# A change to a kernel

A Trainium2 kernel in raw Bass. Each change is traced through the code before it is run; then its result is given, and at the end why.

## The inputs

From the reference program:

~~~python
D_MODEL = 1024
BATCH = 1
SEQ = 256
DEPTH = 2
N_MIXERS = 4
EPS = 1e-6
Q_BLOCK = 128
CHUNK = 128
MLA_HEADS = 8
MLA_NOPE = 128
MLA_ROPE = 64
MLA_V = 128
MLA_Q_LORA = 384
MLA_KV_LORA = 256
ROPE_THETA = 10000.0
DIFF_HEADS = 8
DIFF_HD = D_MODEL // (2 * DIFF_HEADS)
MLSTM_HEADS = 8
MLSTM_QK = D_MODEL // 2 // MLSTM_HEADS
MLSTM_V = D_MODEL // MLSTM_HEADS
RET_HEADS = D_MODEL // 256
RET_QK = 256
RET_V = 2 * D_MODEL // RET_HEADS
FFN_HIDDEN = 2816
CONV_W = 3
DEPTH_2 = 1
HEAD_DIM = 64
MOBA_HEADS = 8
MOBA_BLOCK = 256
MOBA_TOPK = 3
DSA_HEADS = 8
DSA_MAX_TOPK = 256
IDX_HEADS = 8
IDX_DIM = 64
N_GROUPS = 4
EXPERTS_PER_GROUP = 8
N_EXPERTS = N_GROUPS * EXPERTS_PER_GROUP
EXPERT_TOPK = 2
EXPERT_FF = 512
DISPATCH_BLOCK = 256
Q_CHUNK = 128
RMS_EPS = 1e-6
NEG = -1e30
MOBA_WIDTH = MOBA_HEADS * HEAD_DIM
DSA_WIDTH = DSA_HEADS * HEAD_DIM
IDX_SCALE = (IDX_HEADS * IDX_DIM) ** -0.5
IN_COLS = sum(IN_SIZES)
SPLIT_POINTS = tuple(int(v) for v in np.cumsum(IN_SIZES)[:-1])
def setup_inputs(seed=0):
    out = dict(first_inputs(seed))
    for name, value in second_inputs(seed + 1).items():
        if name != "x":
            out[name + "_2"] = value
    return out
def setup_inputs(seed=0):
    import zlib
    import numpy as np
    out = dict(_drawn_inputs(seed))
    spreads = {}
    factors = {'ffn_conv_b': 3.262,
     'diff_subln_g': 3.859,
     'g_mix_2': 4.96,
     'g_ffn_2': 4.033,
     'b_group_2': 8.0,
     'b_expert_2': 8.0,
     'g_final_2': 2.836}
    for name, (base, spread) in spreads.items():
        noise = np.random.default_rng([zlib.crc32(name.encode()), seed]).standard_normal(out[name].shape)
        drawn = base * np.exp(spread * noise) if base else spread * noise
        out[name] = __import__('jax').numpy.asarray(drawn.astype(out[name].dtype))
    for name, factor in factors.items():
        out[name] = (out[name] * factor).astype(out[name].dtype)
    return out
~~~

## The kernel

This version passes the check below. Parts that the changes do not touch are left out, as marked.

~~~python
from contextlib import ExitStack
import numpy as np
import concourse.bass as bass
from concourse import mybir
F32 = mybir.dt.float32
F32R = mybir.dt.float32r
I32 = mybir.dt.int32
ALU = mybir.AluOpType
ACT = mybir.ActivationFunctionType
AX = mybir.AxisListType.X
P = 128
S = 256
NT = S // P
D = 1024
KT = D // P
EPS = 1e-6
NEG = -1e30
QL, KVL = 384, 256
MH, MN, MR = 8, 128, 64
MLA_SCALE = float(MN + MR) ** -0.5
DH = 8
HD = 64
HD_SCALE = float(HD) ** -0.5
F = 2816
FT = F // P
FM = FT // 2
LAM_INIT = 0.8 - 0.6 * float(np.exp(-0.3))
TOPK = min(256, S // 4)
IDX_SCALE = float(8 * 64) ** -0.5
NE, EF = 32, 512
NG, EPG = 4, 8
CAP = 64
ROUNDS = S // CAP
NP = NE // 2
PIECE = 2048
RING = 6
PARTS = 3
SLOT = 4096
SLOTS = 6
C_ID, C_TRI, C_ONE, C_IOTA = 0, 128, 256, 384
C_DIST = 448
C_CAUS = C_DIST + NT * S
C_COS = C_CAUS + NT * S
C_SIN = C_COS + NT * HD
C_END = C_SIN + NT * HD
def constants():
# ... lines 47 to 54 left out
    for t in range(NT):
# ... lines 56 to 59 left out
        c[:, C_COS + t * HD:C_COS + (t + 1) * HD] = np.tile(np.cos(ang), 2)
# ... lines 61 to 63 left out
STAGES = {"mla_att": (MH, 1, 0), "diff_att": (DH, 2, 4), "moba_att": (8, 1, 4), "dsa_att": (8, 1, 4)}
# ... lines 65 to 109 left out
def build(nc, A, cst, out):
    G, W = plan()
    ctx = ExitStack()
    with ctx:
        def sb(name, shape, dt=F32):
            return ctx.enter_context(nc.sbuf_tensor(name, shape, dt))
        def sem(name):
            return ctx.enter_context(nc.semaphore(name))
        bank = [ctx.enter_context(nc.psum_tensor(f"bank{b}", [P, 512], F32)) for b in range(8)]
        with nc.sbuf_tensor("raw", [P, RING, PIECE], F32) as raw, \
                nc.sbuf_tensor("high", [P, PARTS, PIECE], F32R) as high, \
                nc.sbuf_tensor("low", [P, PARTS, PIECE], F32R) as low:
            pass
        ring = sb("ring", [P, SLOTS, SLOT])
        cs = sb("cs", [P, C_END])
        prow = sb("prow", [P, 5, P])
        subT = sb("subT", [P, 1])
        convT = sb("convT", [P, 2, 4, 2, FT])
        gpre, gpost = sb("gpre", [P, D]), sb("gpost", [P, D])
        wr = sb("wr", [P, KT, NG + NE])
        br = sb("br", [P, NG + NE])
        lamp = sb("lamp", [P, 4, HD])
        h = sb("h", [P, NT, D])
        xn = sb("xn", [P, NT, D])
        xh, xl = sb("xh", [P, KT, S], F32R), sb("xl", [P, KT, S], F32R)
        hh, hl = sb("hh", [P, 4, S], F32R), sb("hl", [P, 4, S], F32R)
        st = sb("st", [P, 64])
        att = sb("att", [P, 4, 2, 2, 2])
        room = sb("room", [P, 11648])
        def view(at, n):
            return room[:, at:at + n]
        def r3(ap, **k):
            return ap.rearrange("p (a b) -> p a b", **k)
        qT, kT = r3(view(0, 2048), b=S), r3(view(2048, 2048), b=S)
        vtok = r3(view(4096, 2048), b=D)
        otok = r3(view(6144, 2048), b=D)
        sc_sb = view(8192, 2048).rearrange("p (c j t k) -> p c j t k", c=2, j=2, t=NT)
        rt = r3(view(8192, 1024), b=512)
        qrT = r3(view(9216, 1024), b=S)
        rr = r3(view(10240, 1024), b=512)
        pT = view(10240, 1024).rearrange("p (c k q) -> p c k q", c=2, k=NT)
        krT = view(11264, 256)
        scratch = view(11520, 128)
        pr_sb = xn[:, :, :].rearrange("p a (b c) -> p (a b) c", c=NT * S)
        def prob(hd, j, maps, t, k0=0, n=S):
            return pr_sb[:, (maps * hd + j) % 4, t * S + k0:t * S + k0 + n]
# ... lines 156 to 162 left out
        relu = r3(view(6144, 1024), b=NT * S)
        score = sb("score", [P, NT, S])
        selm = r3(prow[:, 0:4, :].rearrange("p a b -> p (a b)"), b=S)
        work = [score[:, :, :], selm]
# ... lines 167 to 181 left out
        xT = r3(view(8192, 2048), b=S)
        flag = sb("flag", [P, 1], I32)
        wi, top8 = sb("wi", [P, NT, 8]), sb("top8", [P, NT, 8])
        ss_o, rs_o = sb("ss_o", [P, 16]), sb("rs_o", [P, 16])
        w8 = rb[:, 0:8]
        r_top = [rb[:, 8 + 2 * n:10 + 2 * n] for n in range(5)]
# ... lines 188 to 190 left out
        r_sel = r3(rb[:, 112:128], b=EPG)
        r_prod = rb[:, 128:192].rearrange("p (t g e) -> p t g e", t=NT, g=NG)
        bank_full = [sem(f"bank_full{b}") for b in range(8)]
        bank_moved = [sem(f"bank_moved{b}") for b in range(8)]
        arrived = [[sem(f"arrived{c}_{a}") for a in range(2)] for c in range(SLOTS)]
        halves_used = sem("halves_used")
        piece_here = [sem(f"piece_here{b}") for b in range(RING)]
        high_ready, low_ready, pieces_used = sem("high_ready"), sem("low_ready"), sem("pieces_used")
        x_high = sem("x_high")
        gpre_here, gpost_here = sem("gpre_here"), sem("gpost_here")
        s_const, s_tables, s_rows, s_x, s_gains, s_mla = (
            sem(n) for n in ("s_const", "s_tables", "s_rows", "s_x", "s_gains", "s_mla"))
        vec = sem("vec")
        h_ready, h_squares = sem("h_ready"), sem("h_squares")
        xn_ready = sem("xn_ready")
        down_squares, down_ready = sem("down_squares"), sem("down_ready")
        roped = sem("roped")
        post_squares = sem("post_squares")
        neg_max, exped, probs = sem("neg_max"), sem("exped"), sem("probs")
        o_ready, scored, mixed_ready = sem("o_ready"), sem("scored"), sem("mixed_ready")
        lam_dots, lam_exps = sem("lam_dots"), sem("lam_exps")
        up_full, centre, conv_done = sem("up_full"), sem("centre"), sem("conv_done")
        conv_step, g_squared, g_inner, tanhed, g_half, hid_high, hid_ready = (
            sem(n) for n in ("conv_step", "g_squared", "g_inner", "tanhed", "g_half", "hid_high", "hid_ready"))
        params_set, ffn_full = sem("params_set"), sem("ffn_full")
        logits_max, logits_exp, mask_ready, flag_ready = (
            sem(n) for n in ("logits_max", "logits_exp", "mask_ready", "flag_ready"))
        sel_ready, selg_ready, xg_full, xg_ready, h1_full, h3_full, silu_ready, hidden_ready = (
            sem(n) for n in ("sel_ready", "selg_ready", "xg_full", "xg_ready", "h1_full", "h3_full",
                             "silu_ready", "hidden_ready"))
        hidT_full, hidT_ready, sgT_full, sgT_ready, y_full, y_ready, pos_step, moe_full = (
            sem(n) for n in ("hidT_full", "hidT_ready", "sgT_full", "sgT_ready", "y_full", "y_ready",
                             "pos_step", "moe_full"))
        zeros_ready = sem("zeros_ready")
        out_ready, stored = sem("out_ready"), sem("stored")
        def full(eng, g):
            eng.wait_ge(bank_full[g % 8], g // 8 + 1)
        def moved(eng, g):
            eng.wait_ge(bank_moved[g % 8], g // 8 + 1)
        def slot(c, k, n):
            return ring[:, c, 0:k * n].rearrange("p (k n) -> p k n", k=k)
        def parts(p, k, n):
            return [x[:, p % PARTS, 0:k * n].rearrange("p (k n) -> p k n", k=k) for x in (high, low)]
# ... lines 234 to 241 left out
        WIDTH = [PIECE] * W["end"]
# ... lines 243 to 245 left out
        TILES = [(t, 0) for t in range(NT)]
        TILE_HALVES = [(t, q) for t in range(NT) for q in range(2)]
        HALVES = [(t, q) for q in range(2) for t in range(NT)]
        block = ctx.enter_context(nc.Block())
        @block.sync
        def _(sp):
            def load(p, moves, turn=0):
                if p >= RING:
                    sp.wait_ge(low_ready, p - RING + 1 + RING * turn)
                for dst, src in moves:
                    sp.dma_start(dst, src).then_inc(piece_here[p % RING], 16)
            def weights(p, w, pieces):
                w = w.rearrange("(k p) n -> p k n", p=P)
                for k0, k, c0, n in pieces:
# ... lines 260 to 263 left out
                    p += 1
            def rows_on(dst, src):
                sp.dma_start(dst, src.rearrange("(r m) -> r m", m=P)).then_inc(s_rows, 16)
            def pre_gains(n, src):
                if n:
# ... lines 269 to 300 left out
            def square(p, w):
                weights(p, w, [(k, 2, 0, D) for k in range(0, w.shape[0] // P, 2)])
# ... lines 303 to 310 left out
            def ffn(l, behind):
                b = W[f"ffn{l}"]
                ffn_up(b, l, 0)
                ffn_up(b + 1, l, 1)
                for m in range(1, 3):
                    ffn_up(b + 3 * m - 1, l, 2 * m)
                    ffn_up(b + 3 * m, l, 2 * m + 1)
                    ffn_down(b + 3 * m + 1, l, m - 1)
                behind()
                with sp.Fori(0, 4) as i:
                    for s in range(2):
                        ffn_up(b + 8 + 3 * s, l, 4 * i + (6 + 2 * s), i)
                        ffn_up(b + 9 + 3 * s, l, 4 * i + (7 + 2 * s), i)
                        ffn_down(b + 10 + 3 * s, l, 2 * i + (2 + s), i)
                ffn_down(b + 32, l, 10)
# ... lines 326 to 404 left out
        def _(pe):
# ... lines 406 to 414 left out
            def end(ins, g):
                ins.then_inc(bank_full[g % 8], 1)
# ... lines 417 to 420 left out
            def transposes(g, blocks):
# ... lines 422 to 429 left out
                end(ins, g)
            def x_transposed(name, site):
                for q in range(2):
                    for t in range(NT):
                        pe.wait_ge(xn_ready, 4 * site + 2 * q + t + 1)
                        transposes(G[name] + 2 * q + t, [xn[:, t, P * k:P * k + P] for k in range(4 * q, 4 * q + 4)])
                for t in range(NT):
                    moved(pe, G[name] + t)
                late.extend([G[name] + 2, G[name] + 3])
# ... lines 439 to 441 left out
            WAIT = 44
# ... lines 443 to 480 left out
            def square_out(name, p0, x):
                by_token(G[name], p0, x, [2] * (x[0].shape[1] // 2), [512, 512], order=lambda c, t: 2 * t + c)
            def attention(name, q_of, k_of, values, by_tokens, ready, between=None):
                heads, maps, _ = STAGES[name]
                sc, tr, ou, _ = attention_groups(name, G[name])
                for g in ready:
                    moved(pe, g)
                for s in range(heads + 3):
                    if s < heads:
                        for j in range(maps):
                            b = begin(sc[s, j])
                            for t in range(NT):
                                qs, ks = q_of(s, j), k_of(s, j)
                                for n in range(len(qs)):
                                    ins = pe.matmul(b[:, t * S:t * S + S], qs[n][:, t * P:t * P + P], ks[n],
                                                    start=n == 0, stop=n == len(qs) - 1)
                                    if t == 0:
                                        behind(ins)
                            end(ins, sc[s, j])
                    if s == 1 and between:
                        between()
                    if 2 <= s < heads + 2:
                        hd = s - 2
                        pe.wait_ge(probs, att_done[0] + hd + 1)
                        b = begin(tr[hd])
                        for k in range(NT):
                            for t in range(NT):
                                ins = pe.transpose(b[:, k * S + t * P:k * S + t * P + P],
                                                   prob(hd, 0, maps, t, k * P, P), ident)
                        end(ins, tr[hd])
                    if s >= 3:
                        hd = s - 3
                        moved(pe, tr[hd])
                        b = begin(ou[hd])
                        if by_tokens:
                            for t in range(NT):
                                for k in range(NT):
                                    ins = pe.matmul(b[:, t * P:t * P + P], pT[:, hd % 2, k, t * P:t * P + P],
                                                    values(hd, k), start=k == 0, stop=k == NT - 1)
                        else:
                            v = [values(hd, k) for k in range(NT)]
                            m = v[0].shape[1]
                            at = 64 * (hd % 2) if m == 64 else 0
                            for k in range(NT):
                                ins = pe.matmul(b[at:at + m, 0:S], v[k], pT[:, hd % 2, k, :],
                                                start=k == 0, stop=k == NT - 1)
                        end(ins, ou[hd])
                att_done[0] += heads
# ... lines 529 to 532 left out
            X = (xh, xl)
# ... lines 534 to 591 left out
            def ffn(l):
                b = W[f"ffn{l}"]
                n0 = l * FT
                def up(p, j, turn=0):
                    pe.wait_ge(low_ready, p + 1 + RING * turn)
                    w = [y[:, p % PARTS, :].rearrange("p (k a n) -> p k a n", a=2, n=P) for y in (high, low)]
                    for a in range(2):
                        for k in range(KT):
                            k_tile(k)
                            first, ins = product(bank[j % 4][:, a * S:a * S + S], [y[:, k, a, :] for y in w],
                                                 [y[:, k, :] for y in X], k == 0, k == KT - 1)
                            behind(first)
                    ins.then_inc(up_full, 1)
                    owed[0] += 1
                def down(p, j, n, turn=0, start=False, stop=False):
                    pe.wait_ge(low_ready, p + 1 + RING * turn)
                    w = parts(p, 2, D)
                    for x in range(2):
                        pe.wait_ge(hid_ready, n + (n0 + 1 + x))
                        for t in range(NT):
                            for hf in range(2):
                                first, ins = product(bank[4 + 2 * t + hf][:, :],
                                                     [y[:, (j + x) % 4, t * P:t * P + P] for y in (hh, hl)],
                                                     [y[:, x, 512 * hf:512 * hf + 512] for y in w],
                                                     start and x == 0, stop and x == 1)
                                behind(first)
                                if stop and x == 1:
                                    ins.then_inc(ffn_full, 1)
                    owed[0] += 1
                up(b, 0)
                up(b + 1, 1)
                for m in range(1, 3):
                    up(b + 3 * m - 1, 2 * m)
                    up(b + 3 * m, 2 * m + 1)
                    down(b + 3 * m + 1, 2 * m - 2, 2 * m - 2, start=m == 1)
                with pe.Fori(0, 4) as i:
                    for s in range(2):
                        up(b + 8 + 3 * s, 6 + 2 * s, i)
                        up(b + 9 + 3 * s, 7 + 2 * s, i)
                        down(b + 10 + 3 * s, 4 + 2 * s, 4 * i + (4 + 2 * s), i)
                down(b + 32, FT - 2, FT - 2, stop=True)
# ... lines 633 to 697 left out
            def halves(ap):
                return lambda s, j: [ap[64 * (s % 2):64 * (s % 2) + 64, s // 2, :]]
            def gates(a):
                for n in range(2):
                    by_token(G["g" + a] + 2 * n, W["g" + a] + 2 * n, X, [4, 4], [512])
# ... lines 703 to 832 left out
        def _(act):
# ... lines 834 to 838 left out
                act.activation(high[:, p % PARTS, 0:n], raw[:, p % RING, 0:n], ACT.Copy).then_inc(high_ready, 1)
            def split(last):
                while ready[0] <= min(last, W["end"] - 1):
                    high_of(ready[0], WIDTH[ready[0]])
                    ready[0] += 1
            def squares(dst, src, junk, done):
                act.activation(junk, src, ACT.Square, accum_out=dst).then_inc(done, 1)
            def h_sums(site):
                for t in range(NT):
                    if site == 0:
                        act.wait_ge(s_x, 32)
                    else:
                        act.wait_ge(h_ready, 2 * (site - 1) + t + 1)
                    squares(st[:, t:t + 1], h[:, t, :], xn[:, t, :], h_squares)
            def copy(g, dst, src, func=ACT.Copy):
                full(act, g)
                act.activation(dst, src, func).then_inc(bank_moved[g % 8], 1)
            def high_part(g, dst, src, scale=1.0):
                full(act, g)
                act.activation(dst, src, ACT.Copy, scale=scale).then_inc(x_high, 1)
            def high_tiles(name, order, n, first=0, scale=1.0):
                for x, (t, q) in enumerate(order):
                    g = G[name] + x
                    high_part(g, xh[:, first + n * q:first + n * q + n, t * P:t * P + P],
                              bank[g % 8][:, 0:n * P].rearrange("p (a b) -> p a b", b=P), scale)
            def tiles(g, dst, t, n):
                copy(g, dst[:, 0:n, t * P:t * P + P], bank[g % 8][:, 0:n * P].rearrange("p (a b) -> p a b", b=P))
            def out_sums(banks):
                for n, (b, wait) in enumerate(banks):
                    wait(act)
                    squares(st[:, 2 + n:3 + n], bank[b][:, :], view(6400 + 512 * n, 512), post_squares)
            def group_banks(g0):
                return [((g0 + n) % 8, lambda e, g=g0 + n: full(e, g)) for n in range(4)]
            def ffn_banks(l):
                return [(4 + n, lambda e, n=n: e.wait_ge(ffn_full, 4 * l + n + 1)) for n in range(4)]
            heads_done = [0]
            def attention(name, scale, biased, output, between=None):
                heads, maps, _ = STAGES[name]
                sc, tr, ou, _ = attention_groups(name, G[name])
                for s in range(heads + 3):
                    c = s % 2
                    if s < heads:
                        act.wait_ge(neg_max, heads_done[0] + s + 1)
                        if maps == 2 and s >= 2:
                            full(act, tr[s - 2])
                        for j in range(maps):
                            for t in range(NT):
                                src = sc_sb[:, c, j, t, :] if biased else bank[sc[s, 0] % 8][:, t * S:t * S + S]
                                ins = act.activation(prob(s, j, maps, t), src, ACT.Exp,
                                                     bias=att[:, 1, c, j, t:t + 1], scale=scale,
                                                     accum_out=att[:, 2, c, j, t:t + 1])
                                if biased:
                                    ins.then_inc(exped, 1)
                                elif t == NT - 1:
                                    ins.then_inc(bank_moved[sc[s, 0] % 8], 1)
                    if s == 1 and between:
                        between()
                    if 2 <= s < heads + 2:
                        g = tr[s - 2]
                        copy(g, pT[:, s % 2].rearrange("p k q -> p (k q)"), bank[g % 8][:, :])
                    if s >= 3:
                        output(ou[s - 3], s - 3, bank[ou[s - 3] % 8])
                heads_done[0] += heads
            h_sums(0)
            split(1)
            high_tiles("x0", HALVES, 4)
            split(W["dkv"] + 1)
            for t in range(NT):
                full(act, G["mla_down"] + t)
                squares(st[:, 6 + t:7 + t], bank[(G["mla_down"] + t) % 8][:, 0:QL], view(6144 + QL * t, QL), down_squares)
            split(W["uq"] + 1)
            for t in range(NT):
                full(act, G["mla_down"] + 2 + t)
                squares(st[:, 8 + t:9 + t], bank[(G["mla_down"] + 2 + t) % 8][:, 0:KVL],
                        view(6144 + 2 * QL + KVL * t, KVL), down_squares)
            high_tiles("mla_t", TILES, 3)
            high_tiles("mla_t2", TILES, 2, first=3)
            for x in range(4):
                split(W["uq"] + x + 2)
                g = G["mla_qn"] + x
                copy(g, view(512 * x, 512), bank[g % 8][:, :])
            for n in range(2):
                split(W["ukv"] + n + 2)
                for x in range(2):
                    g = G["mla_kv"] + 4 * n + x
                    copy(g, view(2048 + 512 * (2 * n + x), 512), bank[g % 8][:, :])
                for t in range(NT):
                    g = G["mla_kv"] + 4 * n + 2 + t
                    copy(g, vtok[:, t, 512 * n:512 * n + 512], bank[g % 8][:, :])
            for t in range(NT):
                tiles(G["mla_qrt"] + t, qrT, t, 4)
            split(W["ukv"] + 4)
            attention("mla_att", MLA_SCALE, False, lambda g, hd, b: high_part(g, xh[:, hd, :], b[:, 0:S]))
            split(W["mla_wo"] + 5)
            out_sums(group_banks(G["mla_o"]))
            def tile(n, b, par):
                act.wait_ge(up_full, 1 + n)
                for a in range(2):
                    act.activation(fbuf[b][a], bank[b][:, a * S:a * S + S], ACT.Identity,
                                   bias=par(3, a), scale=par(1, a)).then_inc(centre, 1)
                act.wait_ge(conv_done, 1 + n)
                act.activation(fbuf[b][2], fbuf[b][0], ACT.Square, scale=0.044715 ** 0.5).then_inc(g_squared, 1)
                act.wait_ge(g_inner, 1 + n)
                act.activation(fbuf[b][5], fbuf[b][3], ACT.Tanh, scale=(2 / np.pi) ** 0.5).then_inc(tanhed, 1)
            def ffn(l):
                b = W[f"ffn{l}"]
                n0 = l * FT
                for m in range(3):
                    for x in range(2):
                        j = 2 * m + x
                        split(b + 3 * m + 2 + x)
                        tile(n0 + j, j % 4, lambda w, a: convT[:, l, w, a, j:j + 1])
                    split(b + 3 * m + 4)
                with act.Fori(0, 4) as i:
                    for s in range(2):
                        for x in range(2):
                            high_of(b + 11 + 3 * s + x, turn=i)
                            if s == 0 and x == 0:
                                act.wait_ge(params_set, i + (4 * l + 1))
                            j = 2 * s + x
                            tile(4 * i + (n0 + 6 + j), (6 + j) % 4, lambda w, a: cpar[:, w, a, j:j + 1])
                        high_of(b + 13 + 3 * s, turn=i)
                ready[0] = b + 3 * FM + 2
            h_sums(1)
            high_tiles("x1", HALVES, 4)
            ffn(0)
            out_sums(ffn_banks(0))
            h_sums(2)
            high_tiles("x2", HALVES, 4)
            act.wait_ge(lam_dots, 1)
            act.activation(st[:, 12:14], st[:, 10:12], ACT.Exp).then_inc(lam_exps, 1)
            for x in range(8):
                split(min(W["qk"] + x + 3, W["v"] + 1))
                g = G["diff_q"] + x
                copy(g, view(512 * x, 512), bank[g % 8][:, :])
            split(W["v"] + 2)
            def diff_values():
                for hf in range(2):
                    split(W["v"] + 2 * hf + 3)
                    for t in range(NT):
                        g = G["diff_v"] + 2 * hf + t
                        copy(g, vtok[:, t, 512 * hf:512 * hf + 512], bank[g % 8][:, :])
                split(W["v"] + 6)
            def head_out(g, hd, b):
                full(act, g)
                for t in range(NT):
                    act.activation(xl[:, hd, t * P:t * P + P], b[:, t * P:t * P + P], ACT.Square,
                                   accum_out=ss_o[:, 8 * t + hd:8 * t + hd + 1])
                copy(g, otok[:, :, P * hd:P * hd + P], b[:, 0:S].rearrange("p (t d) -> p t d", t=NT))
            attention("diff_att", HD_SCALE, True, head_out, diff_values)
            act.wait_ge(o_ready, 1)
            high_tiles("diff_t", TILE_HALVES, 4, scale=st[:, 15:16])
            split(W["diff_wo"] + 5)
            out_sums(group_banks(G["diff_o"]))
            h_sums(3)
            high_tiles("x3", HALVES, 4)
            ffn(1)
            out_sums(ffn_banks(1))
            h_sums(4)
            high_tiles("x4", HALVES, 4)
            split(W["ki"] + 2)
            for t in range(NT):
                tiles(G["qi_t"] + t, qiT, t, 4)
            split(W["qa"] + 3)
            for t in range(NT):
                g = G["ki_t"] + t
                copy(g, kiT[:, t * P:t * P + P], bank[g % 8][:, 0:P])
            split(W["qa"] + 4)
            for hd in range(8):
                if hd >= 2:
                    act.wait_ge(scored, hd - 1)
                g = G["index"] + hd
                full(act, g)
                act.activation(relu[:, hd % 2, :], bank[g % 8][:, :], ACT.Relu).then_inc(bank_moved[g % 8], 1)
            for name, behind, dst in [("qa", "ka", qaT), ("va", "va", va), ("ka", "va", kaT),
                                      ("qb", "kb", qbT), ("vb", "vb", vb), ("kb", "vb", kbT)]:
                split(W[behind] + 3)
                for t in range(NT):
                    if name[0] == "v":
                        g = G[name] + t
                        copy(g, dst[:, t, :], bank[g % 8][:, :])
                    else:
                        tiles(G[name + "_t"] + t, dst, t, 4)
            def gates(a, sig):
                for n in range(2):
                    split(W["g" + a] + 2 * n + 3)
                    for t in range(NT):
                        g = G["g" + a] + 2 * n + t
                        copy(g, sig[:, t, 512 * n:512 * n + 512], bank[g % 8][:, :], ACT.Sigmoid)
                split(W["g" + a] + 6)
            def half_heads(o):
                def one(g, hd, b):
                    at = 64 * (hd % 2)
                    high_part(g, o[at:at + 64, hd // 2, :], b[at:at + 64, 0:S])
                return one
            split(W["ga"] + 2)
            attention("moba_att", HD_SCALE, True, half_heads(hh), lambda: gates("a", siga))
            gates("b", sigb)
            attention("dsa_att", HD_SCALE, True, half_heads(xh), lambda: split(W["pb"] + 2))
            split(W["pb"] + 3)
            high_tiles("mix_t", TILE_HALVES, 4)
            split(W["end"])
            h_sums(5)
            for t in range(NT):
                tiles(G["x5"] + t, xT, t, 4)
            act.activation(hh[:, 0:2, :], cs[:, 0:2 * S].rearrange("p (a b) -> p a b", b=S), ACT.Copy,
                           scale=0.0).then_inc(zeros_ready, 1)
            for n in range(2):
                act.wait_ge(logits_max, n + 1)
                act.activation(r_exp[n], r_dif[n], ACT.Exp).then_inc(logits_exp, 1)
            def pair(n):
                act.wait_ge(h1_full, 1 + n)
                act.activation(silu, bank[0][:, :], ACT.Silu).then_inc(silu_ready, 1)
                act.wait_ge(hidT_full, 1 + n)
                act.activation(hidT.rearrange("p a b -> p (a b)"), bank[0][:, :], ACT.Copy).then_inc(hidT_ready, 1)
                for hf in range(2):
                    act.wait_ge(y_full, 2 * n + (1 + hf))
                    act.activation(ysb[:, 512 * hf:512 * hf + 512], bank[1 + hf][:, :], ACT.Copy).then_inc(y_ready, 1)
            with act.Fori(0, NP) as i:
                pair(i)
# ... lines 1059 to 1065 left out
        def _(dve):
            steps = [0]
            def link(ins):
                steps[0] += 1
                ins.then_inc(vec, 1)
                dve.wait_ge(vec, steps[0])
            def rsqrt(dst, src, n, scale):
                v, a = st[:, 32:32 + n], st[:, 48:48 + n]
                if n == 2:
                    v2 = st[:, 34:36]
                    dve.tensor_scalar(v2, src, -0.5 * scale, -0.5 * EPS, ALU.mult, ALU.add)
                link(dve.tensor_scalar(v, src, scale, EPS, ALU.mult, ALU.add))
                link(dve.tensor_scalar(a.bitcast(I32), v.bitcast(I32), 1, None, ALU.arith_shift_right))
                link(dve.tensor_scalar(dst.bitcast(I32), a.bitcast(I32), -1, 0x5f3759df, ALU.mult, ALU.add))
                for _ in range(3):
                    if n == 2:
                        for c in range(2):
                            y = dst[:, c:c + 1]
                            ins = dve.scalar_tensor_tensor(a[:, c:c + 1], y, y, v2[:, c:c + 1], ALU.mult, ALU.mult)
                        link(ins)
                    else:
                        link(dve.tensor_tensor(a, dst, dst, ALU.mult))
                        link(dve.scalar_tensor_tensor(a, a, -0.5, v, ALU.mult, ALU.mult))
                    link(dve.scalar_tensor_tensor(dst, a, 1.5, dst, ALU.add, ALU.mult))
            def spread(ap, *shape):
                return ap.unsqueeze(len(ap.shape)).to_broadcast([P, *shape])
            def blocks(ap, n):
                return ap[:, 0:n * P].rearrange("p (a b) -> p a b", b=P)
            x_parts = [0]
            def low_part(g, low_, high_, src, scale=None):
                x_parts[0] += 1
                dve.wait_ge(x_high, x_parts[0])
                if scale is None:
                    ins = dve.tensor_tensor(low_, src, high_, ALU.subtract)
                else:
                    ins = dve.scalar_tensor_tensor(low_, src, scale, high_, ALU.mult, ALU.subtract)
                ins.then_inc(bank_moved[g % 8], 1)
            def low_tiles(name, order, n, first=0, scale=None):
                for i, (t, q) in enumerate(order):
                    g = G[name] + i
                    x = [y[:, first + n * q:first + n * q + n, t * P:t * P + P] for y in (xl, xh)]
                    low_part(g, x[0], x[1], blocks(bank[g % 8], n), scale)
            def normed(site):
                dve.wait_ge(h_squares, 2 * site + 2)
                rsqrt(st[:, 16:18], st[:, 0:2], 2, 1.0 / D)
                dve.wait_ge(gpre_here, 16 * (site + 1))
                for t, q in HALVES:
                    x = slice(512 * q, 512 * q + 512)
                    dve.scalar_tensor_tensor(xn[:, t, x], h[:, t, x], st[:, 16 + t:17 + t], gpre[:, x],
                                             ALU.mult, ALU.mult).then_inc(xn_ready, 1)
            def x_transposed(name, site):
                normed(site)
                low_tiles(name, HALVES, 4)
            def post(site, banks, ring_groups):
                dve.wait_ge(gpost_here, 16 * (site + 1))
                for n, b in enumerate(banks):
                    t, hf = divmod(n, 2)
                    dve.wait_ge(post_squares, 4 * site + n + 1)
                    ins = dve.tensor_tensor(xn[:, t, 512 * hf:512 * hf + 512], bank[b][:, :],
                                            gpost[:, 512 * hf:512 * hf + 512], ALU.mult)
                    ins.then_inc(bank_moved[b] if ring_groups else vec, 1)
                if not ring_groups:
                    steps[0] += 4
                sums = st[:, 2:6].rearrange("p (t h) -> p t h", h=2)
                link(dve.tensor_tensor(st[:, 18:20], sums[:, :, 0], sums[:, :, 1], ALU.add))
                rsqrt(st[:, 16:18], st[:, 18:20], 2, 1.0 / D)
                for g in ring_groups or []:
                    moved(dve, g)
                for t in range(NT):
                    dve.scalar_tensor_tensor(h[:, t, :], xn[:, t, :], st[:, 16 + t:17 + t], h[:, t, :],
                                             ALU.mult, ALU.add).then_inc(h_ready, 1)
            rotations = {}
            def rope(g, t, nh, dst=None, done=roped, off=0):
                if rotations:
                    last = rotations["last"]
                    dve.wait_ge(last, rotations[last.name])
                rotations[done.name] = rotations.get(done.name, 0) + 1
                rotations["last"] = done
                src = bank[g % 8][:, off:off + nh * HD].rearrange("p (h two d) -> p h two d", two=2, d=32)
                t1 = rt[:, 0, 0:nh * HD].rearrange("p (h d) -> p h d", d=HD)
# ... lines 1146 to 1152 left out
                moved(dve, g)
                if dst is None:
                    dve.tensor_tensor(rr[:, t, 0:nh * HD], rt[:, 0, 0:nh * HD], rt[:, 1, 0:nh * HD],
                                      ALU.add).then_inc(roped, 1)
                else:
                    a, b = (rt[:, y, 0:HD].unsqueeze(1).to_broadcast([P, 2, HD]) for y in range(2))
                    dve.tensor_tensor(dst, a, b, ALU.add).then_inc(done, 1)
            exps_done = [0]
            def attention(name, scale, bias=None, output=None, between=None):
                heads, maps, _ = STAGES[name]
                sc, tr, ou, _ = attention_groups(name, G[name])
                for s in range(heads + 4):
                    if s < heads:
                        c = s % 2
                        for j in range(maps):
                            g = sc[s, j]
                            full(dve, g)
                            src = bank[g % 8][:, :].rearrange("p (t k) -> p t k", t=NT)
                            if bias:
                                ap, factor = bias(s)
                                dve.scalar_tensor_tensor(sc_sb[:, c, j], ap, factor, src, ALU.mult,
                                                         ALU.add).then_inc(bank_moved[g % 8], 1)
                                moved(dve, g)
                                src = sc_sb[:, c, j]
                            link(dve.tensor_reduce(att[:, 0, c, j, :], src, AX, ALU.max))
                        dve.tensor_scalar(att[:, 1, c, 0:maps, :], att[:, 0, c, 0:maps, :], -scale, None,
                                          ALU.mult).then_inc(neg_max, 1)
                    if s >= 4 and output:
                        output(ou[s - 4], s - 4, bank[ou[s - 4] % 8])
                    if 1 <= s <= heads:
                        hd, c = s - 1, (s - 1) % 2
                        if bias:
                            exps_done[0] += NT * maps
                            dve.wait_ge(exped, exps_done[0])
                        else:
                            moved(dve, sc[hd, 0])
                        link(dve.reciprocal(att[:, 3, c, 0:maps, :], att[:, 2, c, 0:maps, :]))
                        if maps == 2:
                            link(dve.tensor_scalar(att[:, 3, c, 1, :], att[:, 3, c, 1, :], st[:, 14:15], None, ALU.mult))
                            for t in range(NT):
                                p1 = prob(hd, 1, maps, t)
                                ins = dve.tensor_scalar(p1, p1, att[:, 3, c, 1, t:t + 1], None, ALU.mult)
                            link(ins)
                        for t in range(NT):
                            p0, r0 = prob(hd, 0, maps, t), att[:, 3, c, 0, t:t + 1]
                            if maps == 2:
                                ins = dve.scalar_tensor_tensor(p0, p0, r0, prob(hd, 1, maps, t), ALU.mult, ALU.add)
                            else:
                                ins = dve.tensor_scalar(p0, p0, r0, None, ALU.mult)
                        ins.then_inc(probs, 1)
                    if s == 1 and between:
                        between()
            x_transposed("x0", 0)
            dve.wait_ge(s_tables, 16)
            g = G["mla_down"]
            dve.wait_ge(down_squares, 2)
            rsqrt(st[:, 20:22], st[:, 6:8], 2, 1.0 / QL)
            dve.wait_ge(s_mla, 32)
            for t in range(NT):
                dve.scalar_tensor_tensor(cqn[:, t, :], bank[(g + t) % 8][:, 0:QL], st[:, 20 + t:21 + t],
                                         gpost[:, 0:QL], ALU.mult, ALU.mult).then_inc(bank_moved[(g + t) % 8], 1)
            dve.wait_ge(down_squares, 4)
            rsqrt(st[:, 22:24], st[:, 8:10], 2, 1.0 / KVL)
            for t in range(NT):
                dve.scalar_tensor_tensor(ckvn[:, t, :], bank[(g + 2 + t) % 8][:, 0:KVL], st[:, 22 + t:23 + t],
                                         gpost[:, QL:QL + KVL], ALU.mult, ALU.mult)
                rope(g + 2 + t, t, 1, krr[:, t, :].rearrange("p (a b) -> p a b", a=2), down_ready, off=KVL)
# ... lines 1220 to 1242 left out
            def tile(n, b, par):
                x, u = [fbuf[b][a] for a in range(2)], [bank[b][:, a * S:a * S + S] for a in range(2)]
                dve.wait_ge(centre, 2 * n + 2)
                for a in range(2):
                    ins = dve.scalar_tensor_tensor(x[a][:, 1:S], u[a][:, 0:S - 1], par(0, a), x[a][:, 1:S],
                                                   ALU.mult, ALU.add)
                ins.then_inc(conv_step, 1)
                dve.wait_ge(conv_step, n + 1)
                for a in range(2):
                    ins = dve.scalar_tensor_tensor(x[a][:, 0:S - 1], u[a][:, 1:S], par(2, a), x[a][:, 0:S - 1],
                                                   ALU.mult, ALU.add)
                ins.then_inc(conv_done, 1)
                dve.wait_ge(g_squared, n + 1)
                dve.scalar_tensor_tensor(fbuf[b][3], fbuf[b][2], 1.0, x[0], ALU.add, ALU.mult).then_inc(g_inner, 1)
                dve.wait_ge(tanhed, n + 1)
                dve.scalar_tensor_tensor(fbuf[b][2], fbuf[b][5], 1.0, x[0], ALU.add, ALU.mult).then_inc(g_half, 1)
                dve.wait_ge(g_half, n + 1)
                dve.scalar_tensor_tensor(fbuf[b][4], fbuf[b][2], 0.5, x[1], ALU.mult, ALU.mult)
                dve.scalar_tensor_tensor(hh[:, b, :], fbuf[b][2], 0.5, x[1], ALU.mult, ALU.mult).then_inc(hid_high, 1)
                dve.wait_ge(hid_high, n + 1)
                dve.tensor_tensor(hl[:, b, :], fbuf[b][4], hh[:, b, :], ALU.subtract).then_inc(hid_ready, 1)
            def ffn(l):
                for j in range(6):
                    tile(l * FT + j, j % 4, lambda w, a: convT[:, l, w, a, j:j + 1])
                with dve.Fori(0, 4) as i:
                    dve.tensor_copy(cpar[:, :, :, :], convT[:, l, :, :, bass.ds(4 * i + 6, 4)]).then_inc(params_set, 1)
                    dve.wait_ge(params_set, i + (4 * l + 1))
                    for x in range(4):
                        tile(4 * i + (l * FT + 6 + x), (6 + x) % 4, lambda w, a: cpar[:, w, a, x:x + 1])
# ... lines 1272 to 1278 left out
            link(dve.tensor_tensor(lp, lv[:, :, 0, :], lv[:, :, 1, :], ALU.mult))
            dve.tensor_reduce(st[:, 10:12], lp, AX, ALU.add).then_inc(lam_dots, 1)
            dve.wait_ge(lam_exps, 1)
            link(dve.tensor_tensor(st[:, 14:15], st[:, 12:13], st[:, 13:14], ALU.subtract))
            link(dve.tensor_scalar(st[:, 14:15], st[:, 14:15], LAM_INIT, -1.0, ALU.add, ALU.mult))
            link(dve.tensor_scalar(st[:, 15:16], subT[:, :], 1.0 - LAM_INIT, None, ALU.mult))
            attention("diff_att", HD_SCALE, lambda s: (dist, -(2.0 ** -(s + 1.0)) / HD_SCALE))
            for g in attention_groups("diff_att", G["diff_att"])[2].values():
                moved(dve, g)
            rsqrt(rs_o[:, 0:16], ss_o[:, 0:16], 16, 1.0 / P)
            for t in range(NT):
                o3 = otok[:, t].rearrange("p (h d) -> p h d", d=P)
                dve.tensor_tensor(o3, o3, spread(rs_o[:, 8 * t:8 * t + 8], 8, P), ALU.mult).then_inc(o_ready, 1)
            low_tiles("diff_t", TILE_HALVES, 4, scale=st[:, 15:16])
            post(2, [(G["diff_o"] + n) % 8 for n in range(4)], range(G["diff_o"], G["diff_o"] + 4))
            x_transposed("x3", 3)
# ... lines 1295 to 1326 left out
            def output(low_, high_):
                def one(g, hd, b):
                    at = 64 * (hd % 2)
                    low_part(g, low_[at:at + 64, hd // 2, :], high_[at:at + 64, hd // 2, :], b[at:at + 64, 0:S])
                return one
# ... lines 1332 to 1365 left out
            for t in range(NT):
# ... lines 1367 to 1371 left out
                moved(dve, G["hyb_o"] + 2 * t + 1)
                dve.tensor_copy(st[:, 24:25], h[:, t, 0:1]).then_inc(h_ready, 1)
            normed(5)
            for t in range(NT):
# ... lines 1376 to 1383 left out
            link(dve.tensor_scalar(w8, cs[:, C_IOTA:C_IOTA + 8], -1.0, 8.0, ALU.mult, ALU.add))
            def minus_max(dst, src, top, n):
                link(dve.tensor_reduce(top, src, AX, ALU.max))
                return dve.tensor_tensor(dst, src, spread(top, NT, n), ALU.subtract)
            def first_max(hot, dif, top, n):
                w = w8[:, 0:n].unsqueeze(1).to_broadcast([P, NT, n])
# ... lines 1390 to 1417 left out
            link(dve.tensor_tensor(r_hot[1], r_hot[1], r_hot[2], ALU.add))
            for dst, src in [(gate, r_sel), (mask, r_hot[1])]:
                for t in range(NT):
                    ins = dve.tensor_tensor(dst[:, t].rearrange("p (g e) -> p g e", g=NG),
                                            r_hot[0][:, t, :].unsqueeze(2).to_broadcast([P, NG, EPG]),
                                            src[:, t, :].unsqueeze(1).to_broadcast([P, NG, EPG]), ALU.mult)
# ... lines 1424 to 1429 left out
            link(dve.tensor_scalar(posm, posm, -1.0, None, ALU.add))
            dve.tensor_reduce(st[:, 25:26], bank[g % 8][:, 2 * NE:3 * NE], AX, ALU.max).then_inc(bank_moved[g % 8], 1)
            moved(dve, g)
            dve.tensor_scalar(flag[:, :], st[:, 25:26], CAP + 0.5, None, ALU.is_gt).then_inc(flag_ready, 1)
            iota = cs[:, C_IOTA:C_IOTA + CAP].unsqueeze(1).to_broadcast([P, 2, CAP])
            def of_pair(ap, t, i):
                return ap[:, t, bass.ds(2 * i, 2)].unsqueeze(2).to_broadcast([P, 2, CAP])
# ... lines 1437 to 1465 left out
            one_round(0)
            over = dve.value_load(flag[0:1, 0:1], min_val=0, max_val=1)
            with dve.If(over):
                with dve.Fori(1, ROUNDS) as r:
                    dve.tensor_scalar(posm, posm, -float(CAP), None, ALU.add).then_inc(pos_step, 1)
                    dve.wait_ge(pos_step, r)
                    one_round(r * NP)
            for t in range(NT):
                for hf in range(2):
                    dve.wait_ge(moe_full, 2 * t + hf + 1)
                    x = h[:, t, 512 * hf:512 * hf + 512]
                    ins = dve.tensor_tensor(x, x, bank[4 + 2 * t + hf][:, :], ALU.add)
                ins.then_inc(h_ready, 1)
            dve.wait_ge(h_squares, 14)
            rsqrt(st[:, 16:18], st[:, 0:2], 2, 1.0 / D)
            dve.wait_ge(gpost_here, 5 * 16)
            for t in range(NT):
                dve.scalar_tensor_tensor(xn[:, t, :], h[:, t, :], st[:, 16 + t:17 + t], gpost[:, :],
                                         ALU.mult, ALU.mult).then_inc(out_ready, 1)
_INS = ["x", "norm_g", "ffn_w_up", "ffn_conv_w", "ffn_conv_b", "ffn_w_down", "mla_w_dq", "mla_q_norm_g", "mla_w_uq",
        "mla_w_dkv", "mla_kv_norm_g", "mla_w_ukv", "mla_w_o", "diff_w_qkv", "diff_lambda", "diff_subln_g", "diff_w_o",
        "g_mix_2", "w_in_2", "w_proj_a_2", "w_proj_b_2", "w_out_2", "g_ffn_2", "w_group_2", "b_group_2", "w_expert_2",
        "b_expert_2", "w1_2", "w3_2", "w2_2", "g_final_2"]
def kernel(**inputs):
    import concourse.bacc as _bacc
    from concourse.bass_utils import run_bass_kernel_spmd as _run
    nc = _bacc.Bacc("TRN2", target_bir_lowering=False, num_devices=1)
    arrays, aps = {}, {}
    for name in _INS:
        a = np.ascontiguousarray(inputs[name])
        arrays[f"in_{name}"] = a
        aps[name] = nc.dram_tensor(f"in_{name}", a.shape, mybir.dt.from_np(a.dtype), kind="ExternalInput").ap()
    arrays["constants"] = constants()
    cst = nc.dram_tensor("constants", (P, C_END), F32, kind="ExternalInput").ap()
    out = nc.dram_tensor("out", (1, S, D), F32, kind="ExternalOutput").ap()
# ... lines 1501 to 1504 left out
~~~

## The check

Each version is built for the chip and then run in the instruction-level simulator with its race detector on. The run must end, and the outputs must be finite and agree with the reference within bounds. A version can fail by a data race, a semaphore race, a deadlock, NaN or inf, wrong values, a read of memory that it has not written, or a refusal by the build. The simulator fills memory that was never written with NaN and refuses most reads of bytes that still belong to an earlier tile.

## Change 1, to the kernel above

~~~diff
--- before.py
+++ after.py
@@ -202,6 +202,7 @@
             sem(n) for n in ("s_const", "s_tables", "s_rows", "s_x", "s_gains", "s_mla"))
         vec = sem("vec")
         h_ready, h_squares = sem("h_ready"), sem("h_squares")
+        eps_set, sums_ready, guessed = sem("eps_set"), sem("sums_ready"), sem("guessed")
         xn_ready = sem("xn_ready")
         down_squares, down_ready = sem("down_squares"), sem("down_ready")
         roped = sem("roped")
@@ -850,6 +851,13 @@
                     else:
                         act.wait_ge(h_ready, 2 * (site - 1) + t + 1)
                     squares(st[:, t:t + 1], h[:, t, :], xn[:, t, :], h_squares)
+                act.wait_ge(h_squares, 2 * site + 2)
+                guess(st[:, 0:2])
+            def guess(sums):
+                act.activation(st[:, 16:18], sums, ACT.Abs_reciprocal_sqrt, bias=st[:, 30:31],
+                               scale=1.0 / D).then_inc(guessed, 1)
+            def load_table(func, col):
+                act.activation(st[:, col:col + 1], st[:, 30:31], func)
             def copy(g, dst, src, func=ACT.Copy):
                 full(act, g)
                 act.activation(dst, src, func).then_inc(bank_moved[g % 8], 1)
@@ -866,7 +874,12 @@
             def out_sums(banks):
                 for n, (b, wait) in enumerate(banks):
                     wait(act)
+                    if n == 0:
+                        outs_done[0] += 1
                     squares(st[:, 2 + n:3 + n], bank[b][:, :], view(6400 + 512 * n, 512), post_squares)
+                act.wait_ge(sums_ready, outs_done[0])
+                guess(st[:, 18:20])
+            outs_done = [0]
             def group_banks(g0):
                 return [((g0 + n) % 8, lambda e, g=g0 + n: full(e, g)) for n in range(4)]
             def ffn_banks(l):
@@ -899,6 +912,8 @@
                     if s >= 3:
                         output(ou[s - 3], s - 3, bank[ou[s - 3] % 8])
                 heads_done[0] += heads
+            act.wait_ge(eps_set, 1)
+            load_table(ACT.Abs_reciprocal_sqrt, 40)
             h_sums(0)
             split(1)
             high_tiles("x0", HALVES, 4)
@@ -929,6 +944,7 @@
                 tiles(G["mla_qrt"] + t, qrT, t, 4)
             split(W["ukv"] + 4)
             attention("mla_att", MLA_SCALE, False, lambda g, hd, b: high_part(g, xh[:, hd, :], b[:, 0:S]))
+            load_table(ACT.Abs_reciprocal_sqrt, 41)
             split(W["mla_wo"] + 5)
             out_sums(group_banks(G["mla_o"]))
             def tile(n, b, par):
@@ -962,6 +978,7 @@
             h_sums(1)
             high_tiles("x1", HALVES, 4)
             ffn(0)
+            load_table(ACT.Abs_reciprocal_sqrt, 42)
             out_sums(ffn_banks(0))
             h_sums(2)
             high_tiles("x2", HALVES, 4)
@@ -986,6 +1003,7 @@
                                    accum_out=ss_o[:, 8 * t + hd:8 * t + hd + 1])
                 copy(g, otok[:, :, P * hd:P * hd + P], b[:, 0:S].rearrange("p (t d) -> p t d", t=NT))
             attention("diff_att", HD_SCALE, True, head_out, diff_values)
+            load_table(ACT.Abs_reciprocal_sqrt, 43)
             act.wait_ge(o_ready, 1)
             high_tiles("diff_t", TILE_HALVES, 4, scale=st[:, 15:16])
             split(W["diff_wo"] + 5)
@@ -993,6 +1011,7 @@
             h_sums(3)
             high_tiles("x3", HALVES, 4)
             ffn(1)
+            load_table(ACT.Abs_reciprocal_sqrt, 44)
             out_sums(ffn_banks(1))
             h_sums(4)
             high_tiles("x4", HALVES, 4)
@@ -1035,12 +1054,14 @@
             attention("moba_att", HD_SCALE, True, half_heads(hh), lambda: gates("a", siga))
             gates("b", sigb)
             attention("dsa_att", HD_SCALE, True, half_heads(xh), lambda: split(W["pb"] + 2))
+            load_table(ACT.Abs_reciprocal_sqrt, 45)
             split(W["pb"] + 3)
             high_tiles("mix_t", TILE_HALVES, 4)
             split(W["end"])
             h_sums(5)
             for t in range(NT):
                 tiles(G["x5"] + t, xT, t, 4)
+            load_table(ACT.Exp, 46)
             act.activation(hh[:, 0:2, :], cs[:, 0:2 * S].rearrange("p (a b) -> p a b", b=S), ACT.Copy,
                            scale=0.0).then_inc(zeros_ready, 1)
             for n in range(2):
@@ -1087,6 +1108,15 @@
                         link(dve.tensor_tensor(a, dst, dst, ALU.mult))
                         link(dve.scalar_tensor_tensor(a, a, -0.5, v, ALU.mult, ALU.mult))
                     link(dve.scalar_tensor_tensor(dst, a, 1.5, dst, ALU.add, ALU.mult))
+            def refined(dst, src):
+                v2, a = st[:, 34:36], st[:, 48:50]
+                dve.tensor_scalar(v2, src, -0.5 / D, -0.5 * EPS, ALU.mult, ALU.add)
+                guesses[0] += 1
+                dve.wait_ge(guessed, guesses[0])
+                link(dve.tensor_tensor(a, dst, dst, ALU.mult))
+                link(dve.tensor_tensor(a, a, v2, ALU.mult))
+                link(dve.scalar_tensor_tensor(dst, a, 1.5, dst, ALU.add, ALU.mult))
+            guesses = [0]
             def spread(ap, *shape):
                 return ap.unsqueeze(len(ap.shape)).to_broadcast([P, *shape])
             def blocks(ap, n):
@@ -1107,7 +1137,7 @@
                     low_part(g, x[0], x[1], blocks(bank[g % 8], n), scale)
             def normed(site):
                 dve.wait_ge(h_squares, 2 * site + 2)
-                rsqrt(st[:, 16:18], st[:, 0:2], 2, 1.0 / D)
+                refined(st[:, 16:18], st[:, 0:2])
                 dve.wait_ge(gpre_here, 16 * (site + 1))
                 for t, q in HALVES:
                     x = slice(512 * q, 512 * q + 512)
@@ -1127,8 +1157,9 @@
                 if not ring_groups:
                     steps[0] += 4
                 sums = st[:, 2:6].rearrange("p (t h) -> p t h", h=2)
-                link(dve.tensor_tensor(st[:, 18:20], sums[:, :, 0], sums[:, :, 1], ALU.add))
-                rsqrt(st[:, 16:18], st[:, 18:20], 2, 1.0 / D)
+                dve.tensor_tensor(st[:, 18:20], sums[:, :, 0], sums[:, :, 1], ALU.add).then_inc(sums_ready, 1)
+                dve.wait_ge(sums_ready, site + 1)
+                refined(st[:, 16:18], st[:, 18:20])
                 for g in ring_groups or []:
                     moved(dve, g)
                 for t in range(NT):
@@ -1202,6 +1233,7 @@
                         ins.then_inc(probs, 1)
                     if s == 1 and between:
                         between()
+            dve.memset(st[:, 30:31], EPS).then_inc(eps_set, 1)
             x_transposed("x0", 0)
             dve.wait_ge(s_tables, 16)
             g = G["mla_down"]
@@ -1477,7 +1509,7 @@
                     ins = dve.tensor_tensor(x, x, bank[4 + 2 * t + hf][:, :], ALU.add)
                 ins.then_inc(h_ready, 1)
             dve.wait_ge(h_squares, 14)
-            rsqrt(st[:, 16:18], st[:, 0:2], 2, 1.0 / D)
+            refined(st[:, 16:18], st[:, 0:2])
             dve.wait_ge(gpost_here, 5 * 16)
             for t in range(NT):
                 dve.scalar_tensor_tensor(xn[:, t, :], h[:, t, :], st[:, 16 + t:17 + t], gpost[:, :],
~~~

### Trace

1. Hunks in diff order.
 - Three semaphores: `eps_set`, `sums_ready`, `guessed`.
 - `h_sums` gains a self wait on `h_squares` and `guess(st[:, 0:2])`. `guess` writes `st[:, 16:18]` with bias `st[:, 30:31]`. `load_table(func, col)` reads `st[:, 30:31]` and writes `st[:, col:col + 1]`.
 - `out_sums` counts `outs_done`, waits on `sums_ready`, then calls `guess(st[:, 18:20])`.
 - ACT waits on `eps_set`; `load_table` is called with columns 40, 41, 42, 43, 44, 45 and 46 at seven places.
 - DVE `refined` uses `st[:, 34:36]` and `st[:, 48:50]`, waits on `guessed`, and makes one Newton step.
 - `normed`, `post` and the final norm call `refined`; `post` signals `sums_ready`.
 - DVE `memset(st[:, 30:31], EPS)` increments `eps_set`.

2. Do the `guessed` counts pair up? The printed ACT order is h_sums(0), out_sums, h_sums(1), out_sums, h_sums(2), out_sums, h_sums(3), out_sums, h_sums(4), h_sums(5), and the final sums in lines left out. `dve.wait_ge(h_squares, 14)` equals 2·6+2, which fits h_sums(6). DVE calls `refined` from normed 0, post 0, normed 1, through post 3, normed 4, normed 5 and the final norm. Both sides make 11, in the same order, as far as printed. First trip: guess 1 meets wait 1; a middle trip, post 2, meets wait 6; the last meets 11.

3. Can `sums_ready` hang? ACT puts four squares into `post_squares` before `act.wait_ge(sums_ready, outs_done[0])`. DVE waits for `4 * site + n + 1`, at most 4 at site 0, then adds and increments. For sites 0 to 3 the values are 1 to 4 on both sides. Then ACT guesses and DVE's `guessed` wait is met. No cycle appears. The self wait `2 * site + 2` counts two squares per site, so it is met by the two just issued.

4. Does ACT overwrite `st[:, 16:18]` while DVE still reads the old factors? Before guess in h_sums(1), ACT has waited for `h_ready` 1 and 2, which the two readers in `post` increment. Before guess in out_sums, the readers are the four `xn` products of `normed`; each increments `xn_ready`, PE waits for these before the transposes, and `high_tiles` waits for those banks in `full`. For site 5 the h_ready values 9 and 10 follow the copies of `h[:, t, 0:1]`, and normed(4)'s readers are behind the x4 transposes. These accesses are ordered.

5. Are the bias and sums written first? `memset(st[:, 30:31], EPS)` increments `eps_set`, and ACT waits for 1 before its first `load_table`. `st[:, 0:2]` is covered by the self wait on `h_squares`; `st[:, 18:20]` by `sums_ready`. DVE's next write of `st[:, 18:20]` follows its `guessed` wait, so ACT's read has ended. In `refined`, `v2` is written before a linked multiply and read after that link; the multiply stands between writer and reader on the strict FIFO engine.

6. Is the arithmetic sound? The guess is 1/sqrt(sum/D + EPS). `v2` is -0.5·(sum/D + EPS), because the scale is -0.5/D and the addend -0.5·EPS. Then `a = y*y*v2` and `dst = (a + 1.5)*y` is the usual Newton step. The Trainium skill (ScalarE: Activation LUTs) warns of known accuracy trouble with `Rsqrt` and `Reciprocal`; it does not give the accuracy of `Abs_reciprocal_sqrt`. A moderately wrong guess is squared away by the step. All operands are SBUF float32, and the bias is one column per partition.

7. Are columns 40 to 46 free? `st` has 64 columns. `rsqrt` takes `v, a = st[:, 32:32 + n], st[:, 48:48 + n]`. With n = 2 this is 32:34 and 48:50, clear of the new columns. One printed call has n = 16: `rsqrt(rs_o[:, 0:16], ss_o[:, 0:16], 16, 1.0 / P)`. There `v` is `st[:, 32:48]`, which contains all of 40 to 46, and `a` is `st[:, 48:64]`. So the seven columns are scratch of that call, and each must be ordered against it.

8. Columns 40, 41, 42: written by ACT before the diff attention. Later ACT instructions on the same FIFO engine increment semaphores that DVE waits for before the n = 16 call, so they come before it. Columns 44 to 46: ACT reaches them after `act.wait_ge(o_ready, 1)` and later sites; `o_ready` follows the linked chain that reads `v`. These are ordered too.

9. Column 43: what stands between it and the n = 16 call? ACT:
 `attention("diff_att", HD_SCALE, True, head_out, diff_values)`
 `load_table(ACT.Abs_reciprocal_sqrt, 43)`
 `act.wait_ge(o_ready, 1)`
 The last act of the attention is s = 10, hd = 7: `head_out` makes two squares and a `copy` that increments `bank_moved`. DVE:
 `for g in attention_groups("diff_att", G["diff_att"])[2].values(): moved(dve, g)`
 followed at once by the n = 16 `rsqrt`. DVE's last wait is met by that copy, and `load_table` comes after the copy with no increment of its own. DVE then writes `st[:, 32:48]` with `tensor_scalar(v, src, scale, EPS, ...)` and reads `v` in the shift and three Newton rounds. Nothing orders ACT's write of `st[:, 43:44]` against any of them.

10. Might the `o_ready` wait close it? It is after the `load_table`, and it only holds later ACT work. `o_ready` itself is given after the whole `rsqrt`, so it cannot put the table load before DVE's write. The Trainium skill (the architecture page) says engines run in parallel and synchronise only through semaphores, so both orders are allowed.

11. What would it do to values? Column 43 is index 11 of `v`, that is t = 1, head 3. If ACT's write lands after DVE's, `v` there becomes about 1/sqrt(EPS + EPS), or whatever the function gives, and that head's norm is wrong. If it lands before, the numbers are right. The ordering fault stands in either case, and the check runs the race detector.

12. Weighing. The counts, bias, guesses and factor reuse close. The remaining fault is the unordered ACT write of `st[:, 43:44]` against DVE's write and reads of `st[:, 32:48]`, present on every schedule as a missing order; wrong values are only a possible consequence. No printed line suggests an unsupported activation function. The forecast is a data race in the diff head norm.

Verdict before the run: it fails with a data race (chance of passing: 5 in 100).

### Result

The version failed with a data race.

~~~text
RaceCondition: Single-core race (core 0)
WRITE(st) without proper synchronization with prior op WRITE(st) which is Activation instruction #316, but this WRITE is only synchronized with Activation instructions through #315.
Prior Instruction I-6558 : ACT Activation out=[dt.float32@st_set+43:[[64, 128], [1, 1]]] in=[dt.float32@st_set+30:[[64, 128], [1, 1]], 0, 1, 0] func=ActivationFunctionType.Abs_reciprocal_sqrt 
Current Instruction I-7822 : DVE TensorScalarPtr wait:S[bank_moved6]>=14 out=[dt.float32@st_set+32:[[64, 128], [1, 16]]] in=[dt.float32@ss_o_set:[[16, 128], [1, 16]], 0.0078125, 0.000001] op0=AluOpType.mult reverse0=False op1=AluOpType.add reverse1=False apply_transpose=False is_tensor_scalar_addr=False is_scalar_tensor_tensor=False is_tensor_tensor_scan=False negate_second_output=False  update:S[vec]++1
~~~

## Trying a fix

Step 9 found this. Activation #316 (I-6558) writes `st` column 43; DVE's I-7822 writes 32 to 47 after `bank_moved6` reaches 14, which covers Activation only through #315. The load must come after the `o_ready` wait, since no column outside the scratch is provably free.

~~~diff
--- before.py
+++ after.py
@@ -1004,6 +1004,6 @@
                 copy(g, otok[:, :, P * hd:P * hd + P], b[:, 0:S].rearrange("p (t d) -> p t d", t=NT))
             attention("diff_att", HD_SCALE, True, head_out, diff_values)
+            act.wait_ge(o_ready, 1)
             load_table(ACT.Abs_reciprocal_sqrt, 43)
-            act.wait_ge(o_ready, 1)
             high_tiles("diff_t", TILE_HALVES, 4, scale=st[:, 15:16])
             split(W["diff_wo"] + 5)
~~~

The first `o_ready` increment follows the last linked step of the 16-column `rsqrt`, so all its accesses to columns 32 to 63 have ended before the load writes column 43. The load still precedes the guess in `out_sums`. No count changes, and the awaited DVE work needs nothing from the load, so no cycle arises. Remaining risk: a later fault hidden by this one, in left-out lines or in the accuracy of the guess. Chance of passing: 88 in 100.

The patched version passed the check.

The pass confirms the order: the load's write to column 43 now follows the increment of `o_ready`, and so DVE's last use of `v`. It does not show timing on a chip, where the patched version was not run. This cures the fault, giving up overlap of that load with DVE's `rsqrt`. The try's "must come after the `o_ready` wait" is false: a separate small tile for `load_table`'s results would also do where SBUF has room for it, and so would an increment on the load that DVE awaits before the 16-column `rsqrt`.

## Why change 1 failed

The rule comes from the message: a later write by another engine must be synchronised through the earlier write itself, not only through the instruction before it. Before the change, in the printed lines, only DVE wrote the scratch columns of `st`, so its own links were enough.

The result could also be wrong on a chip: by the architecture page of the Trainium skill, unsynchronised concurrent access is a real hazard. A write landing among DVE's later reads of `v` would spoil one factor on each partition.

The trace in hindsight. The forecast before the run was right, and step 9 decided it.

Step 11 is false in "about 1/sqrt(EPS + EPS)": `load_table` passes no bias, and the message lists `0, 1, 0` after the input of the activation, which fits a bias of 0 and a scale of 1, so the value is about 1/sqrt(1e-6) = 1000. Its "If ACT's write lands after DVE's ... that head's norm is wrong" is too broad: a write after the last Newton read of `v` spoils nothing.

Step 2's eleventh guess rests on left-out ACT lines, and step 4 partly on left-out `transposes`. The patched version's pass fits the closures of steps 2 to 6, as far as the simulator goes.

To carry over. When a change makes one engine write columns of a tile that another engine also uses, expand every variable-width slice at its largest size. Then check that the added write is ordered against each use it overlaps: either the other engine's wait covers the write itself, not merely the instruction before it, or the write waits until that use has ended.
